# Transformer layer: adaptive modulation, gated recurrence, attention and routed expert MLPs

A Trainium2 kernel in Tile, and a series of changes to it. Each change is traced through the code, then its result is given.

The kernel normalises 256 tokens, projects them with weights split into two float32r parts, runs a gated recurrence and causal attention side by side, and sends the result through routed experts. TensorE accumulates into eight PSUM banks, held at first by the pools `psa`, `psp` and `psx`; VectorE and ScalarE evacuate the results and, with GpSimd, combine them, and weight loads go mostly through the SP queue into slots of `arena`. The tile `misc` is shared by hand: `wgt`, `rows1`, `rows2`, `prior`, `brows`, `shd`, `over` and the attention weights each take a range of its 4096 columns. Ranks of the router's prior biases choose four experts whose weights are loaded early into `place`. Recorded dependencies on overlapping accesses, together with slot counts, order the engines.

## The inputs

The reference program's inputs, by name, type and shape:

~~~text
x: float32 [1, 256, 1024]
c: float32 [1, 1024]
w_ada: float32 [1, 1024, 6144]
b_ada: float32 [1, 6144]
w_in: float32 [1, 1024, 2560]
conv_w: float32 [1, 4, 512]
conv_b: float32 [1, 512]
w_gate_a: float32 [1, 8, 64, 64]
b_gate_a: float32 [1, 8, 64]
w_gate_x: float32 [1, 8, 64, 64]
b_gate_x: float32 [1, 8, 64]
lru_lambda: float32 [1, 512]
rel_bias: float32 [32, 8]
norm_lru_g: float32 [1, 512]
norm_attn_g: float32 [1, 512]
w_out: float32 [1, 1024, 1024]
ln1_g: float32 [1, 1024]
ln1_b: float32 [1, 1024]
w_router_group: float32 [1, 1024, 4]
b_router_group: float32 [1, 4]
w_router_expert: float32 [1, 1024, 32]
b_router_expert: float32 [1, 32]
w1: float32 [1, 32, 1024, 256]
w3: float32 [1, 32, 1024, 256]
w2: float32 [1, 32, 256, 1024]
ln2_g: float32 [1, 1024]
ln2_b: float32 [1, 1024]
~~~

## The kernel

This version passes the check below. Parts that the changes do not touch are left out, as marked.

~~~python
import math
from contextlib import ExitStack
import numpy as np
import concourse.bass as bass
import concourse.tile as tile
from concourse import mybir
from concourse._compat import with_exitstack
F32 = mybir.dt.float32
F32R = mybir.dt.float32r
BF = mybir.dt.bfloat16
I32 = mybir.dt.int32
U32 = mybir.dt.uint32
AF = mybir.ActivationFunctionType
OP = mybir.AluOpType
AX = mybir.AxisListType
PSUM = bass.MemoryType.PSUM
DRAM = bass.MemoryType.DRAM
S, D = 256, 1024
H, DH = 8, 64
NE, DE = 32, 256
KD = D // 128
EPS = 1e-5
ALPHA = 2.0 ** 0.25
LRU_C = 8.0
NEG = -1e30
NB = 32
MAXD = 128
NS, RS = 4, 9
U128, U64, U32N = 7, 8, 8
UA, UB, UC = 1, 1 + U128, 1 + U128 + U64
NU = 1 + U128 + U64 + U32N
class Pack:
    def __init__(self):
        self.cols, self.at, self.n = [], {}, 0
    def put(self, name, a):
        a = np.asarray(a)
        b = np.zeros((128, a.shape[1]), np.float32)
        b[:a.shape[0]] = a
        self.at[name] = (self.n, a.shape[1])
        self.n += a.shape[1]
        self.cols.append(b)
    def array(self):
        return np.ascontiguousarray(np.concatenate(self.cols, 1))
def buckets():
    rel = np.arange(384) - 127
    n = np.maximum(rel, 0)
    half = NB // 2
    big = half + np.floor(np.log(np.maximum(n, 1) / half) / math.log(MAXD / half) * half + 1e-9).astype(int)
    bucket = np.where(n < half, n, np.minimum(big, NB - 1))
    oh = np.zeros((NB + 1, 384))
    oh[bucket, np.arange(384)] = rel >= 0
    oh[NB] = rel < 0
    return oh
def shape_constants(k):
    p = np.arange(128)
    e = np.arange(NE)
    k.put("before", (p[:, None] < p[None, :]).astype(np.float32))
    k.put("e", np.tile(e, (128, 1)))
    k.put("grp", np.tile(e // 8, (128, 1)))
    k.put("seg", np.tile(np.concatenate([(e > 0)] * 3), (128, 1)))
    k.put("p", p[:, None])
    k.put("p2", 2 * p[:, None] + np.arange(2)[None, :])
def pack_inputs(i):
# ... lines 64 to 68 left out
    a.put("iota", np.tile(p, (128, 1)))
    a.put("slot", p[:, None] + 128 * np.arange(NU)[None, :])
    a.put("ubase", np.tile(128 * np.arange(NU), (128, 1)))
    prior = np.stack([i["b_router_expert"][0], np.repeat(i["b_router_group"][0], NE // 4)])
    a.put("prow", np.tile(prior.reshape(1, -1), (128, 1)))
# ... lines 74 to 94 left out
PAR = {"cw": 0, "cb": 16, "ba": 20, "bx": 24, "lam": 28, "gl": 32, "ga": 36}
def arrays_of(inputs):
    i = {k: np.asarray(v) for k, v in inputs.items()}
    a, b, wg, rb, ln = pack_inputs(i)
    r = {k: np.ascontiguousarray(i[k]) for k in ("x", "w_ada", "w_in", "w_out", "w1", "w3", "w2")}
    r["b_ada"] = np.ascontiguousarray(i["b_ada"].reshape(12, 512))
    r["pack_a"], r["pack_b"], r["w_gate"], r["rb"], r["ln"] = a.array(), b.array(), wg, rb, ln
    return r, a.at, b.at
@with_exitstack
def layer(ctx: ExitStack, tc: tile.TileContext, at_a, at_b, x, w_ada, b_ada, w_in, w_out, w1, w3, w2,
# ... lines 105 to 108 left out
    def dump(name, ap):
        if name in dbg:
            sy.dma_start(dbg[name], ap)
    cst = ctx.enter_context(tc.tile_pool(name="cst", bufs=1))
    drm = ctx.enter_context(tc.tile_pool(name="drm", bufs=1, space=DRAM))
    ctx.enter_context(tc.manual_schedule())
    psc = ctx.enter_context(ExitStack())
    psa = psc.enter_context(tc.tile_pool(name="psa", bufs=1, space=PSUM, reuse_waits="tile"))
    psp = psc.enter_context(tc.tile_pool(name="psp", bufs=3, space=PSUM, reuse_waits="tile"))
    psx_ = ctx.enter_context(ExitStack())
    psx = psx_.enter_context(tc.tile_pool(name="psx", bufs=4, space=PSUM, side="right", reuse_waits="tile"))
    chain = ctx.enter_context(ExitStack())
    tmp = chain.enter_context(tc.tile_pool(name="tmp", bufs=2, side="right", reuse_waits="tile"))
    ch = chain.enter_context(tc.tile_pool(name="ch", bufs=1, side="right", reuse_waits="tile"))
    mox = ctx.enter_context(tc.tile_pool(name="mox", bufs=1))
    front = ctx.enter_context(ExitStack())
    misc = front.enter_context(tc.tile_pool(name="mis", bufs=1, reuse_waits="tile")).tile([128, 4096], F32, name="misc")
    early = ctx.enter_context(ExitStack())
    split_pool = early.enter_context(tc.tile_pool(name="spl", bufs=1, reuse_waits="tile"))
    ul = split_pool.tile([128, 2, KD, 256], F32R, name="ul")
    arena = cst.tile([128, 28672], F32, name="arena")
    X = arena[:, 20480:28672]
    def slot(i):
        return arena[:, i * 4096:(i + 1) * 4096]
    def t4(i):
        return X[:, 4096 + i * 1024:4096 + (i + 1) * 1024].rearrange("p (a b) -> p a b", a=4)
    turn = [0]
    def bank(pool=None):
        turn[0] += 1
        return (pool or (psx, psp)[turn[0] % 2]).tile([128, 512], F32, name="b")
    def abank():
        return psa.tile([128, 512], F32, name="a")
    xt = ch.tile([128, 2, D], F32, name="xt")
    pka = cst.tile([128, pack_a.shape[1]], F32, name="pka")
    pkb = ch.tile([128, pack_b.shape[1]], F32, name="pkb")
    wgt = misc[:, 0:1024]
    brows = misc[:, 2048:3072].rearrange("p (g n) -> p g n", g=2)
    def A(name):
        o, w = at_a[name]
        return pka[:, o:o + w]
    def K(name, rows=128):
        o, w = at_b[name]
        return pkb[:rows, o:o + w]
    def P(name, m, n=1):
        o = at_a["par"][0] + PAR[name] + m
        return pka[:, o:o + n]
# ... lines 155 to 157 left out
    def load(s, src):
        n, w = src.shape[1:]
        t = (slot(s) if isinstance(s, int) else s).rearrange("p (k n) -> p k n", k=n)
        for h in range(2):
            q = slice(h * n // 2, (h + 1) * n // 2)
            sy.dma_start(t[:, q], src[:, q])
        return t
    def load_vec(v, q, s):
        return load(s, ada[:, 4 * q:4 * q + 4, v * D:(v + 1) * D])
    def load_ada(g, q, s):
        return load(s, ada[:, 2 * q:2 * q + 2, g * 2048:(g + 1) * 2048])
    def load_win(j, s):
        return load(s, win[:, :, j * 512:(j + 1) * 512])
    def load_wo(j, s):
        return load(s, wov[:, 4 * j:4 * j + 4])
# ... lines 173 to 177 left out
    AD, W = {}, {}
# ... lines 179 to 185 left out
    negh = cst.tile([128, 2], F32, name="negh")
    ve.memset(negh, -0.5)
    ones32 = ch.tile([128, 32], F32, name="ones32")
    ve.memset(ones32, 1.0)
    avg = ch.tile([128, 1], F32, name="avg")
    ve.memset(avg, 1.0 / (32 * 512))
    inv32 = ch.tile([128, 1], F32, name="inv32")
    ve.memset(inv32, 1.0 / 32)
    onesf = ch.tile([128, 128], F32, name="onesf")
    ge.memset(onesf, 1.0)
    oneb = ch.tile([128, 128], BF, name="oneb")
    ge.memset(oneb, 1.0)
    def rstd_of(dst, var):
        ve.tensor_scalar(dst, var, EPS, None, op0=OP.add)
        ge.tensor_tensor(dst, dst, negh[:, :dst.shape[1]], op=OP.pow)
    def stats(src):
        st = tmp.tile([128, 2, 6], F32, name="bst")
        mv = tmp.tile([128, 2], F32, name="bmv", bufs=4)
        rs = tmp.tile([128, 1], F32, name="brs", bufs=4)
        for h in range(2):
            ve.bn_stats(st[:, h], src[h] if isinstance(src, (list, tuple)) else src[:, h * 512:(h + 1) * 512])
        ve.bn_aggr(mv, st)
        rstd_of(rs, mv[:, 1:2])
        return mv, rs
    sil = ch.tile([128, KD], F32, name="sil")
# ... lines 211 to 213 left out
    cd = ch.tile([128, KD, 32], F32, name="cd")
# ... lines 215 to 219 left out
    nx = ch.tile([128, 2, D], F32, name="nx")
# ... lines 221 to 228 left out
    for b in range(4):
        q = slice(2 * b, 2 * b + 2)
        n = nxT[b].rearrange("p (k t) -> p k t", k=2)
        se.activation(ul[:, 0, q], n, AF.Copy)
        ve.tensor_copy(nT[:, q], n)
        ve.tensor_sub(ul[:, 1, q], n, ul[:, 0, q])
    ve.tensor_copy(vr, pv[:H, :384])
    vrd = drm.tile([H, 384], F32, name="vrd")
    se.dma_start(vrd, vr)
    T = X[:, 0:2048].rearrange("p (h j) -> p h j", h=H)
    hb = ch.tile([128, 8], F32, name="hb")
    ge.tensor_scalar(hb, P("ba", 0, 8), 0.5, None, op0=OP.mult)
    sp = ch.tile([128, 6, 4], F32, name="sp")
# ... lines 242 to 258 left out
    cs = ch.tile([128, 2, 4], F32, name="cs")
    ge.tensor_scalar(cs[:, 0], r_, -0.5 * LRU_C, None, op0=OP.mult)
    ge.tensor_scalar(cs[:, 1], r_, 0.5 * LRU_C, None, op0=OP.mult)
    def vec_cols(v):
        pa = abank()
        for k in range(KD):
            for j in range(4):
                te.matmul(pa[32 * j:32 * j + 32, 0:256], cd[:, k], V1[v, k // 4][:, k % 4, j * 256:(j + 1) * 256],
                          start=(k == 0), stop=(k == KD - 1), skip_group_check=True, tile_position=(0, 32 * j))
        r = tmp.tile([128, 256], F32, name="row", bufs=1)
        ve.tensor_copy(r, pa[:, 0:256])
        p = bank(psp if v else psx)
        for s in range(2):
            te.matmul(p[:, s:8:2], r[:, s * 128:(s + 1) * 128], sel4, start=True, stop=True)
        return p[:, 0:8]
    mod1 = ch.tile([128, 2, 8], F32, name="mod1")
# ... lines 275 to 277 left out
    def rows_of(w, scale=None):
        units.extend((w, k, scale) for k in range(KD))
    def ahead(n):
        while len(split) < min(n, len(units)):
            w, k, scale = units[len(split)]
            t = split_pool.tile([128, 2, 512], F32R, name="w", bufs=4)
            if scale is None:
                se.activation(t[:, 0], w[:, k], AF.Copy)
                ve.tensor_sub(t[:, 1], w[:, k], t[:, 0])
            else:
                se.activation(t[:, 0], w[:, k], AF.Copy, scale=scale[:, k:k + 1])
                ve.scalar_tensor_tensor(t[:, 1], w[:, k], scale[:, k:k + 1], t[:, 0], op0=OP.mult, op1=OP.subtract)
            split.append(t)
    def half(bs, m):
        return bs[m // 2][:, (m % 2) * 256:(m % 2) * 256 + 256]
    parts3 = ((0, 0), (0, 1), (1, 0))
    def proj_T(u, pool, after=None):
        bs = [bank(pool) for _ in range(2)]
        for k in range(KD):
            ahead(u + k + 4)
            t = split[u + k]
            for m in range(4):
                for a, b in parts3:
                    te.matmul(half(bs, m), t[:, a, m * 128:(m + 1) * 128], ul[:, b, k], start=(k + m % 2 + a + b == 0),
                              stop=(k == KD - 1 and a == 1), skip_group_check=True)
            if after:
                after(k)
        return bs
    rows_of(W["x"], mod1[:, 1])
    px = proj_T(0, psp)
    W["y"] = load_win(1, 0)
    sy.dma_start(pkb, pack_b)
    rows_of(W["y"])
    p = vec_cols(0)
    ahead(9)
    W["q"] = load_win(2, 3)
    sy.dma_start(wgt, w_gate)
    ge.memset(brows[:, 0], 0.0)
    sy.dma_start(brows[0:128:32, 0], b_ada[4:8])
    AD[1, 0] = load_ada(1, 0, 1)
    ve.tensor_add(mod1[:, 0], p, A("bcol")[:, 0:8])
    shd = misc[:, 3072:3328].rearrange("p (k n) -> p k n", k=KD)
    ve.tensor_copy(shd, mod1[:, 0, :, None].to_broadcast([128, KD, 32]))
    def u_part(k):
        se.activation(ul[:, 0, k], nT[:, k], AF.Identity, scale=mod1[:, 1, k:k + 1], bias=mod1[:, 0, k:k + 1])
        (ge if k % 2 else ve).tensor_scalar(nT[:, k], nT[:, k], mod1[:, 1, k:k + 1], mod1[:, 0, k:k + 1], op0=OP.mult,
                                            op1=OP.add)
        ve.tensor_sub(ul[:, 1, k], nT[:, k], ul[:, 0, k])
    u_part(0)
    u_part(1)
    pb = bank(psx)
    for k in range(KD):
        j = k % 4
        te.matmul(pb[32 * j:32 * j + 32], shd[:, k], W["x"][:, k], start=(k < 4), stop=(k >= 4), skip_group_check=True,
                  tile_position=(0, 32 * j))
    W["k"] = load_win(3, 2)
    sy.dma_start(T, bass.AP(tensor=vrd.tensor, offset=vrd.offset, ap=[[1, 128], [384, H], [1, 256]]))
    AD[1, 1] = load_ada(1, 1, 4)
    rowx = brows[:, 1]
    xb = ch.tile([128, 4], F32, name="xb")
    xl, xc = t4(0), t4(1)
    def shift(m):
        se.activation(xl[:, m], half(px, m), AF.Identity, bias=xb[:, m:m + 1])
    def conv(m):
        se.activation(xc[:, m], xl[:, m], AF.Identity, scale=P("cw", 12 + m), bias=P("cb", m))
        for j in range(1, 4):
            ve.scalar_tensor_tensor(xc[:, m, j:], xl[:, m, :S - j], P("cw", (3 - j) * 4 + m), xc[:, m, j:],
                                    op0=OP.mult, op1=OP.add)
    def after_y(k):
        if k < 6:
            u_part(k + 2)
        if k == 0:
            se.activation(rowx, pb, AF.Copy)
        elif k == 2:
            pb2 = bank(psp)
            for j in range(4):
                te.matmul(pb2[:, j:j + 1], rowx[:, j * 128:(j + 1) * 128], inv32, start=True, stop=True)
            ve.tensor_copy(xb, pb2[:, 0:4])
        elif k < 7 and k > 2:
            shift(k - 3)
        if k > 4:
            conv(k - 5)
    rows_of(W["q"])
    py = proj_T(8, psx, after_y)
    W["v"] = load_win(4, 0)
    gy = nx[:, 1].rearrange("p (m t) -> p m t", m=4)
    for b in range(2):
        se.activation(gy[:, 2 * b:2 * b + 2].rearrange("p a b -> p (a b)"), py[b], AF.Gelu_apprx_tanh)
    trib = ch.tile([128, 128], BF, name="trib")
    ge.tensor_copy(trib, K("before"))
    prior = misc[:, 1792:1857]
    over = misc[:NE, 3456:3520].rearrange("p (a b) -> p a b", a=2)
    def compare_priors():
        row, col = prior[:, :NE], prior[:NE, 2 * NE:]
        ve.tensor_add(row, A("prow")[:, :NE], A("prow")[:, NE:])
        ve.tensor_add(col, A("pcol")[:NE, 0:1], A("pcol")[:NE, 1:2])
        ve.tensor_scalar(over[:, 0], row[:NE], col, None, op0=OP.is_lt)
        ve.scalar_tensor_tensor(over[:, 1], row[:NE], col, K("before")[:NE, :NE], op0=OP.is_equal, op1=OP.mult)
        ve.tensor_add(over[:, 0], over[:, 0], over[:, 1])
    def rank_priors():
        p = bank(psx)
        te.matmul(p[:, :NE], onesf[:NE], over[:, 0], start=True, stop=True)
        ve.tensor_copy(prior[:, NE:2 * NE], p[:, :NE])
    def early_experts():
        row, rank = prior[:, :NE], prior[:, NE:2 * NE]
        ve.tensor_scalar(stat, rank, RS - 0.5, 32.0, op0=OP.is_gt, op1=OP.mult)
        ve.scalar_tensor_tensor(stat, rank, RS + NS - 0.5, stat, op0=OP.is_lt, op1=OP.mult)
        ve.tensor_scalar(e32, rank, 32.0, -32.0 * RS, op0=OP.mult, op1=OP.add)
        eid = ch.tile([128, NS], F32, name="eid")
        for j in range(NS):
            ve.scalar_tensor_tensor(row, rank, float(RS + j), K("e"), op0=OP.is_equal, op1=OP.mult, accum_out=eid[:, j:j + 1])
        ve.tensor_scalar(eos, eid, 128.0, None, op0=OP.mult)
    stat = ch.tile([128, NE], F32, name="stat")
    e32 = ch.tile([128, NE], F32, name="e32")
    eos = ch.tile([128, NS], I32, name="eos")
    def ada_mm(g, q, pt):
        for k in range(2):
            for j in range(4):
                te.matmul(pt[32 * j:32 * j + 32], cd[:, 2 * q + k], AD[g, q][:, k, j * 512:(j + 1) * 512],
                          start=(q == 0 and k == 0), stop=(q == 3 and k == 1), skip_group_check=True, tile_position=(0, 32 * j))
    def ada_rows(pt):
        r = misc[:, 1024:1536]
        ve.tensor_add(r, pt, brows[:, 0])
        return r
    def vec_mm(v, q, pt):
        o = (v - 4) * 256
        for k in range(4):
            for j in range(4):
                te.matmul(pt[32 * j:32 * j + 32, o:o + 256], cd[:, 4 * q + k], V1[v, q][:, k, j * 256:(j + 1) * 256],
                          start=(q + k == 0), stop=(q == 1 and k == 3), skip_group_check=True, tile_position=(0, 32 * j))
    def vec_rows(v, pt):
        o = (v - 4) * 256
        r = misc[:, 1536:1792] if v == 4 else tmp.tile([128, 256], F32, name="row", bufs=1)
        ve.scalar_tensor_tensor(r, pt[:, o:o + 256], 5.0 - v, brows[:, 1, o:o + 256], op0=OP.add, op1=OP.add)
        return r
    wg = wgt.rearrange("p (m g j) -> p m g j", m=4, g=2)
    tha, thx = t4(2), t4(3)
    av, tv = t4(0), tha
    a2 = t4(1)
    hs = t4(1)
    def after_q(k):
        if k == 0:
            conv(3)
        elif k == 1:
            compare_priors()
        elif k == 3:
            pg = [[], []]
            for m in range(4):
                for g in range(2):
                    if m % 2 == 0:
                        pg[g].append(bank(psx))
                    te.matmul(half(pg[g], m), wg[:, m, g], xc[:, m], start=True, stop=True)
            for m in range(4):
                se.activation(tha[:, m], half(pg[0], m), AF.Tanh, scale=0.5, bias=hb[:, m:m + 1])
                se.activation(thx[:, m], half(pg[1], m), AF.Tanh, scale=0.5, bias=hb[:, 4 + m:5 + m])
        elif k == 5:
            exps(0)
# ... lines 435 to 441 left out
    def exps(m):
        se.activation(av[:, m], tha[:, m], AF.Exp, scale=cs[:, 0, m:m + 1], bias=cs[:, 0, m:m + 1])
    def tanhs(m):
        se.activation(tv[:, m], tha[:, m], AF.Tanh, scale=cs[:, 1, m:m + 1], bias=cs[:, 1, m:m + 1])
    def after_k(k):
        if k == 0:
# ... lines 448 to 452 left out
        elif k == 2:
            tanhs(3)
            ve.scalar_tensor_tensor(a2, a2, 1.0, tv, op0=OP.add, op1=OP.mult)
        elif k == 3:
            se.activation(a2, a2, AF.Sqrt, scale=0.25)
        elif k == 4:
            ve.tensor_mul(thx, thx, a2)
        elif k == 5:
            for m in range(4):
                ve.tensor_tensor_scan(hs[:, m], av[:, m], thx[:, m], 0.0, op0=OP.mult, op1=OP.add)
        elif k == 7:
            ve.tensor_mul(hs, hs, gy)
    def mod2_cols(o, rows):
        t = drm.tile(list(rows.shape), F32, name=f"mod2d{o}")
        sy.dma_start(t, rows)
        return lambda e: e.dma_start(mod2p[:, o], t.rearrange("a n -> (a n)").rearrange("(p k) -> p k", k=KD))
    qT = nx[:, 0].rearrange("p (m t) -> p m t", m=4)
    kT = nx[:, 1].rearrange("p (m t) -> p m t", m=4)
    pa1 = abank()
    ada_mm(1, 0, pa1)
    AD[1, 2] = load_ada(1, 2, 1)
    rows_of(W["k"])
    pq = proj_T(16, psp, after_q)
    AD[1, 3] = load_ada(1, 3, 3)
    qh = [qT[:, 2 * b:2 * b + 2].rearrange("p a b -> p (a b)") for b in range(2)]
    se.activation(qh[0], pq[0], AF.Copy, scale=DH ** -0.5)
    ve.tensor_scalar(qh[1], pq[1], DH ** -0.5, None, op0=OP.mult)
    ada_mm(1, 1, pa1)
    V1[4, 0] = load_vec(4, 0, 4)
    rows_of(W["v"])
    ge.memset(brows[:, 1], 0.0)
    sy.dma_start(brows[0:128:32, 1].rearrange("p (v n) -> p v n", v=2),
                 b_ada[8:12].rearrange("(v a) (h n) -> (a h) v n", v=2, h=2))
    pk = proj_T(24, psp, after_k)
    wo = [load_wo(0, 2)]
    ada_mm(1, 2, pa1)
    ada_mm(1, 3, pa1)
    wo.append(load_wo(1, 1))
    V1[4, 1] = load_vec(4, 1, 3)
    for b in range(2):
        se.activation(kT[:, 2 * b:2 * b + 2], pk[b].rearrange("p (a b) -> p a b", a=2)[:, :, ::-1], AF.Copy)
    rows1 = ada_rows(pa1)
    mod2p = mox.tile([128, 2, 8], F32, name="mod2p")
    mod2_cols(0, rows1[64:128:32])(sy)
    sqt = t4(0)
    AT = {}
    def heads(i, b):
        return [4 * (b // 2) + b % 2 + 2 * c for c in range(2)] if i else [b + 2 * c for c in range(4)]
    def scores(i, b, pool=None):
        n, w = (2, 256) if i else (4, 128)
        p = bank(pool)
        q3 = p.rearrange("p (a b) -> p a b", a=n)
        hh = heads(i, b)
        for c, h in enumerate(hh):
            m, r = h // 2, (h % 2) * 64
            te.matmul(q3[:, c], qT[r:r + 64, m, i * 128:(i + 1) * 128], kT[r:r + 64, m, 256 - w:256], start=True, stop=True)
        s = tmp.tile([128, 512], F32, name="s")
        z = tmp.tile([128, 12], F32, name="z")
        s3 = s.rearrange("p (a b) -> p a b", a=n)
        AT[i, b] = s3, z
        ve.tensor_tensor(s3, q3, T[:, hh[0]:hh[-1] + 1:2, 0:w], op=OP.add)
        ve.tensor_reduce(z[:, 0:n], s3, axis=AX.X, op=OP.max, negate=True)
        for c in range(n):
            se.activation(s3[:, c], s3[:, c], AF.Exp, bias=z[:, c:c + 1], accum_out=z[:, 4 + c:5 + c])
    turns = [0]
    def norm(i, b):
        s3, z = AT[i, b]
        n, w = s3.shape[1:]
        ve.reciprocal(z[:, 8:8 + n], z[:, 4:4 + n])
        at = turns[0] % 2 * 512
        turns[0] += 1
        sn = misc[:, at:at + 512].rearrange("p (a b) -> p a b", a=n)
        ve.tensor_tensor(sn, s3[:, :, ::-1], z[:, 8:8 + n, None].to_broadcast([128, n, w]), op=OP.mult)
        AT[i, b] = sn, at
    def pt(i, b):
        sn, at = AT[i, b]
        n, w = sn.shape[1:]
        p = bank()
        for c in range(n):
            for j in range(w // 128):
                o = (j * n + c) * 128
                te.transpose(p[:, o:o + 128], sn[:, c, j * 128:(j + 1) * 128], ident)
        t = misc[:, 3072 + at:3584 + at]
        se.activation(t, p, AF.Copy)
        AT[i, b] = t
    def pv_mm(i, g):
        n = 2 if i else 4
        p = bank()
        for c in range(n):
            for j in range(4 // n):
                for s in range(2):
                    h = heads(i, 2 * g + s)[c]
                    te.matmul(p[s * 64:s * 64 + 64, c * 128:c * 128 + 128], V[:, j, h * 64:(h + 1) * 64],
                              AT[i, 2 * g + s][:, (j * n + c) * 128:(j * n + c) * 128 + 128], start=(j == 0),
                              stop=(j == 4 // n - 1), skip_group_check=True, tile_position=(0, 64 * s))
        m0, o = 2 * g, i * 128
        q = p[:, 0:n * 128].rearrange("p (m t) -> p m t", m=n)
        se.activation(sqa[:, m0:m0 + n, o:o + 128], q, AF.Square)
        for m in range(n):
            ve.tensor_scalar(mT[:, 4 + m0 + m, o:o + 128], q[:, m], P("ga", m0 + m), None, op0=OP.mult)
    V = X[:, 2048:3072].rearrange("p (i d) -> p i d", i=2)
    sqa = t4(3)
    pvv = [bank(psp) for _ in range(2)]
    def v_part(k):
        ahead(32 + k + 4)
        t = split[32 + k]
        for i in range(2):
            for wa, ua in parts3:
                te.matmul(pvv[i], ul[:, ua, k, i * 128:(i + 1) * 128], t[:, wa], start=(k + wa + ua == 0),
                          stop=(k == KD - 1 and wa == 1))
    def rms_rows(sq, pool=None):
        w = sq.shape[2]
        p = bank(pool)
        for m in range(4):
            te.matmul(p[32 * m:32 * m + 32, :w], ones32, sq[:, m], start=True, stop=True, skip_group_check=True,
                      tile_position=(0, 32 * m))
        row = tmp.tile([128, 256], F32, name="row", bufs=1)[:, :w]
        se.activation(row, p[:, :w], AF.Copy)
        return row
    def rms_cols(row, r, pool=None):
        n = r.shape[1]
        p2 = bank(pool)
        for i in range(n):
            te.matmul(p2[:, i:i + 1], row[:, i * 128:(i + 1) * 128], avg, start=True, stop=True)
        rstd_of(r, p2[:, :n])
    def wo_mm(i, h, part, pool=None):
        p = bank(pool)
        for m in range(4):
            k = 4 * part + m
            te.matmul(p, mT[:, k, i * 128:(i + 1) * 128], wo[k // 4][:, k % 4, h * 512:(h + 1) * 512],
                      start=(m == 0), stop=(m == 3))
        return p
    def base(i, h):
        p = wo_mm(i, h, 0)
        sl = slice(h * 512, (h + 1) * 512)
        ve.scalar_tensor_tensor(xt[:, i, sl], p, rl[:, i:i + 1], xt[:, i, sl], op0=OP.mult, op1=OP.add)
    g1b = X[:, 3072:4096]
    for h in range(2):
        ge.partition_broadcast(g1b[:, h * 512:(h + 1) * 512], rows1[32 * h:32 * h + 1])
    for k in range(4):
        ge.tensor_mul(wo[0][:, k], wo[0][:, k], g1b)
    rl = ch.tile([128, 2], F32, name="rl")
    ra = ch.tile([128, 2], F32, name="ra")
    v_part(0)
    se.activation(sqt, hs, AF.Square)
    v_part(1)
    scores(0, 0, psx)
    v_part(2)
    v_part(3)
    row = rms_rows(sqt, psx)
    ahead(40)
    scores(0, 1, psx)
    norm(0, 0)
    v_part(4)
    V1[5, 0] = load_vec(5, 0, 0)
    rms_cols(row, rl, psx)
    for k in range(5, KD):
        v_part(k)
    for i in range(2):
        se.activation(V[:, i], pvv[i], AF.Copy)
    early.close()
    late = ctx.enter_context(tc.tile_pool(name="lat", bufs=1, reuse_waits="tile"))
    last = late.tile([128, 4096], F32, name="last")
    V1[5, 1] = load_vec(5, 1, last)
    merge = ctx.enter_context(ExitStack())
    merge_pool = merge.enter_context(tc.tile_pool(name="mrg", bufs=1, reuse_waits="tile"))
    mT = merge_pool.tile([128, 8, 256], F32, name="mT")
    lnb = merge_pool.tile([128, 2, D], F32, name="lnb")
    for k in range(4):
        ge.tensor_mul(wo[1][:, k], wo[1][:, k], g1b)
    for i in range(2):
        se.activation(xt[:, i], xt[:, i], AF.Copy, scale=ALPHA)
    for m in range(4):
        ve.tensor_scalar(mT[:, m], hs[:, m], P("gl", m), None, op0=OP.mult)
    lnr = t4(2).rearrange("p a b -> p (a b)")
    sy.dma_start(lnr[0:33:32], ln[0:2])
    pa2 = abank()
    ex = {"w1": w1[0].rearrange("e (p k) f -> (e p) (k f)", k=KD), "w3": w3[0].rearrange("e (p k) f -> (e p) (k f)", k=KD),
          "w2": w2[0].rearrange("e (p k) f -> (e p) (k f)", k=2)}
    srows = []
    def load_static(e, part):
        if not srows:
            srows.extend(nc.values_load(eos[0:1, j:j + 1], engines=[mybir.EngineType.SP], min_val=0, max_val=(NE - 1) * 128)
                         for j in range(NS))
        src = ex[("w1", "w3", "w2")[part]][bass.ds(srows[e], 128)]
        sy.dma_start(place[e][1] if part == 2 else place[e][0][:, part * 2048:(part + 1) * 2048], src)
    w2_at = [arena[:, o:o + 2048] for o in (8192, 10240, 4096, 6144, 24576, 26624)]
    place = [(slot(4), w2_at[0]), (slot(3), w2_at[1]), (slot(0), w2_at[2]), (last, w2_at[3])]
    def statics(*parts):
        for e, part in parts:
            load_static(e, part)
# ... lines 644 to 646 left out
    lg = ch.tile([128, 2, 40], F32, name="lg")
    ve.memset(lg, NEG)
    crow = ch.tile([128, 144], F32, name="crow")
    aid = ch.tile([128, 128], F32, name="aid")
    ve.tensor_scalar(aid, ident, ALPHA, None, op0=OP.mult)
    def bn(i, src):
        st = tmp.tile([128, 2, 6], F32, name="bst")
        mv = tmp.tile([128, 2], F32, name="bmv", bufs=4)
        for h in range(2):
            ve.bn_stats(st[:, h], src[:, h * 512:(h + 1) * 512])
        return st, mv
    def bn_end(st, mv):
        rs = tmp.tile([128, 1], F32, name="brs", bufs=4)
        ve.bn_aggr(mv, st)
        rstd_of(rs, mv[:, 1:2])
        return mv, rs
    def z_of(i, bs):
        st = tmp.tile([128, 2, 6], F32, name="bst")
        mv = tmp.tile([128, 2], F32, name="bmv", bufs=4)
        for h in range(2):
            sl = slice(h * 512, (h + 1) * 512)
            ve.scalar_tensor_tensor(xt[:, i, sl], bs[h], ra[:, i:i + 1], xt[:, i, sl], op0=OP.mult, op1=OP.add)
            ve.bn_stats(st[:, h], xt[:, i, sl])
        return bn_end(st, mv)
    def x2_of(i, mv, rs):
        for h in range(2):
            sl = slice(h * 512, (h + 1) * 512)
            ve.scalar_tensor_tensor(xt[:, i, sl], xt[:, i, sl], mv[:, 0:1], lnb[:, 0, sl], op0=OP.subtract, op1=OP.mult)
        for h in range(2):
            sl = slice(h * 512, (h + 1) * 512)
            ve.scalar_tensor_tensor(xt[:, i, sl], xt[:, i, sl], rs, lnb[:, 1, sl], op0=OP.mult, op1=OP.add)
    def raw_T(i):
        zT = t4(3 * i).rearrange("p a b -> p (a b)").rearrange("p (k t) -> p k t", k=KD)
        for b in range(2):
            p = bank(psp)
            for k in range(4):
                te.transpose(p[:, k * 128:(k + 1) * 128], xt[:, i, 4 * b + k::KD], ident)
            se.activation(zT[:, 4 * b:4 * b + 4], p.rearrange("p (a t) -> p a t", a=4), AF.Copy)
        return zT
    def raw_mm(i, zT):
        p = bank(psp)
        for k in range(KD):
            te.matmul(p[:, 0:36], zT[:, k], wsh[:, k, 0:36], start=(k == 0), stop=(k == KD - 1))
        return p
    def raw_end(i, p, st):
        mv, rs = st
        t = tmp.tile([128, 36], F32, name="lgr")
        ve.scalar_tensor_tensor(t, crow[:, 0:36], mv[:, 0:1], p[:, :36], op0=OP.mult, op1=OP.add)
        ve.scalar_tensor_tensor(t, t, rs, crow[:, 72:108], op0=OP.mult, op1=OP.add)
        return t
    def logits(i, t, st):
        mv, rs = st
        ve.scalar_tensor_tensor(t, crow[:, 36:72], mv[:, 0:1], t, op0=OP.mult, op1=OP.add)
        ve.scalar_tensor_tensor(lg[:, i, 0:36], t, rs, crow[:, 108:144], op0=OP.mult, op1=OP.add)
    def cols_of(v):
        return v[:, :, None].to_broadcast([128, KD, 36])
    wsd = ch.tile([128, KD, 36], F32, name="wsd")
    wsum = ch.tile([128, 144], F32, name="wsum")
    def constants():
        ve.tensor_tensor(wsh[:, :, 36:72], wr, cols_of(mod2p[:, 1]), op=OP.mult)
        ve.tensor_tensor(wsh[:, :, 0:36], wsh[:, :, 36:72], cols_of(A("lcol")[:, 0:8]), op=OP.mult)
        ve.tensor_tensor(wsh[:, :, 72:108], wsh[:, :, 36:72], cols_of(A("lcol")[:, 8:16]), op=OP.mult)
        ve.tensor_reduce(wsum[:, 0:108], wsh.rearrange("p k e -> p e k"), axis=AX.X, op=OP.add)
    def constants_mm():
        p = abank()
        te.matmul(p[:, 0:108], onesf, wsum[:, 0:108], start=True, stop=True)
        se.activation(crow[:, 0:72], p[:, 0:72], AF.Copy, scale=-1.0)
        se.activation(crow[:, 72:108], p[:, 72:108], AF.Copy)
    def constants_shift():
        ve.tensor_tensor(wsd, wr, cols_of(mod2p[:, 0]), op=OP.mult)
        ve.tensor_reduce(wsum[:, 108:144], wsd.rearrange("p k e -> p e k"), axis=AX.X, op=OP.add)
    def constants_shift_mm():
        p = bank(psp)
        te.matmul(p[:, 0:36], onesf, wsum[:, 108:144], start=True, stop=False)
        te.matmul(p[:, 0:36], onesf[0:1], K("br", 1), start=False, stop=True)
        se.activation(crow[:, 108:144], p[:, 0:36], AF.Copy)
    norm(0, 1)
    pt(0, 0)
    early_experts()
    vec_mm(4, 0, pa2)
    statics((0, 0), (0, 1))
    pt(0, 1)
    scores(1, 0)
    pv_mm(0, 0)
    scores(1, 1)
    norm(1, 0)
    base(0, 0)
    row = rms_rows(sqa[:, :, 0:128])
    vec_mm(4, 1, pa2)
    rows2 = vec_rows(4, pa2)
    read2 = mod2_cols(1, rows2[0:128:32])
    statics((1, 0), (1, 1))
    pt(1, 0)
    rms_cols(row, ra[:, 0:1])
    norm(1, 1)
    base(0, 1)
    pt(1, 1)
    scores(1, 2, psp)
    bs = [wo_mm(0, h, 1, psx) for h in range(2)]
    lnst = [z_of(0, bs)]
    norm(1, 2)
    scores(1, 3, psp)
    vec_mm(5, 0, pa2)
    statics((2, 0), (2, 1))
    read2(sy)
    pv_mm(1, 0)
    pt(1, 2)
    norm(1, 3)
    constants_shift()
    for i in range(2):
        ge.partition_broadcast(lnb[:, i], lnr[32 * i:32 * i + 1])
    base(1, 0)
    zT0 = raw_T(0)
    x2_of(0, *lnst[0])
    pt(1, 3)
    vec_mm(5, 1, pa2)
    statics((3, 0), (3, 1))
    constants_shift_mm()
    pv_mm(1, 1)
    base(1, 1)
    statics((0, 2), (1, 2))
    constants()
    row = rms_rows(sqa[:, :, 128:256], psp)
    bs = [wo_mm(1, 0, 1, psx)]
    rms_cols(row, ra[:, 1:2], psp)
    st0 = bn_end(*bn(0, x2[:, 0]))
    rows3 = vec_rows(5, pa2)
    bs.append(wo_mm(1, 1, 1, psx))
    statics((2, 2), (3, 2))
    constants_mm()
    pl0 = raw_mm(0, zT0)
    lnst.append(z_of(1, bs))
    place += [(misc, w2_at[4]), (X[:, 0:4096], w2_at[5])]
    nmr = ch.tile([128, 2], F32, name="nmr")
    def parts(i, mv, rs):
        ge.tensor_scalar(nmr[:, i:i + 1], mv[:, 0:1], rs, -1.0, op0=OP.mult, op1=OP.mult)
        se.activation(n2[:, i], x2[:, i], AF.Identity, scale=rs, bias=nmr[:, i:i + 1])
        se.activation(nhl[:, 0, i], n2[:, i], AF.Copy)
    def low_part(i):
        ge.tensor_sub(nhl[:, 1, i], n2[:, i], nhl[:, 0, i])
    psx_.close()
    accp = ctx.enter_context(tc.tile_pool(name="accp", bufs=1, space=PSUM, side="right", reuse_waits="tile"))
    acc = [[accp.tile([128, 512], F32, name=f"acc{i}{h}") for h in range(2)] for i in range(2)]
    def acc_init(i, h):
        te.matmul(acc[i][h], aid, x2[:, i, h * 512:(h + 1) * 512], start=True, stop=False, skip_group_check=True)
    g2b = mox.tile([128, D], F32, name="g2b")
    for j in range(4):
# ... lines 794 to 802 left out
    nhl = ctx.enter_context(tc.tile_pool(name="nhp", bufs=1, reuse_waits="tile")).tile([128, 2, 2, D], F32R, name="nhl")
# ... lines 804 to 808 left out
    sm = ch.tile([128, 2, 8], F32, name="sm")
    em = ch.tile([128, 2, 8], F32, name="em")
    gi = ch.tile([128, 2, 8], U32, name="gi")
    ei = ch.tile([128, 2, 8], U32, name="ei")
    mk = ch.tile([128, 2, NE], F32, name="mk")
    om = ch.tile([128, 2, 2, NE], F32, name="om")
    mb = ch.tile([128, 2, NE], BF, name="mb")
    def top(i):
        ve.max(sm[:, i], lg[:, i, NE:40])
        ve.max_index(gi[:, i], sm[:, i], lg[:, i, NE:40])
        ve.tensor_scalar(mk[:, i], K("grp"), gi[:, i, 0:1], NEG, op0=OP.not_equal, op1=OP.mult)
        ve.tensor_add(mk[:, i], mk[:, i], lg[:, i, :NE])
        ve.max(em[:, i], mk[:, i])
        ve.max_index(ei[:, i], em[:, i], mk[:, i])
        for k in range(2):
            ve.tensor_scalar(om[:, k, i], K("e"), ei[:, i, k:k + 1], None, op0=OP.is_equal)
        ve.tensor_add(mb[:, i], om[:, 0, i], om[:, 1, i])
# ... lines 826 to 828 left out
    dump("lg", lg)
    p = bank(psp)
    te.matmul(p[:, 64:96], oneb, mb[:, 0], start=True, stop=False)
    te.matmul(p[:, 64:96], oneb, mb[:, 1], start=False, stop=True)
# ... lines 833 to 835 left out
    ns = ch.tile([128, NE], F32, name="ns")
    r = ch.tile([128, NE], F32, name="r")
    blk = ch.tile([128, 3, NE], F32, name="blk")
    inc = ch.tile([128, 3, NE], F32, name="inc")
# ... lines 840 to 847 left out
    un = ch.tile([128, 2], F32, name="un")
# ... lines 849 to 856 left out
    eidc = ch.tile([128, 4], F32, name="eidc")
    jnk = ch.tile([128, NE], F32, name="jnk")
# ... lines 859 to 861 left out
    gw = ch.tile([128, 2, 2], F32, name="gw")
    gt = ch.tile([128, 2, 8], F32, name="gt")
    gs = ch.tile([128, 4, 2], F32, name="gs")
    ve.tensor_scalar(gs[:, 0], sm[:, :, 0], -1.0, None, op0=OP.mult)
    ve.tensor_sub(gs[:, 2], em[:, :, 1], em[:, :, 0])
    for i in range(2):
        se.activation(gt[:, i], lg[:, i, NE:40], AF.Exp, bias=gs[:, 0, i:i + 1], accum_out=gs[:, 1, i:i + 1])
    se.activation(gs[:, 2], gs[:, 2], AF.Exp)
    warm = ch.tile([128, 1], F32, name="warm")
    se.activation(warm, ones32[:, 0:1], AF.Silu)
    nui = mox.tile([128, 4], I32, name="nui")
    ve.tensor_copy(nui[:, 0:3], inc[:, :, NE - 1])
    ve.tensor_copy(nui[:, 3:4], un[:, 1:2])
    p2 = bank(psp)
    for a in range(3):
        te.transpose(p2[:, a * 128:(a + 1) * 128], eidc[:, a:a + 1].to_broadcast([128, 128]), ident)
    rk = ch.tile([128, 2, NE], F32, name="rk")
    ve.tensor_copy(rk, p[:, 0:64].rearrange("p (i e) -> p i e", i=2))
    exc = ch.tile([128, 3, NE], F32, name="exc")
    pl = ch.tile([128, 6, NE], F32, name="pl")
# ... lines 882 to 884 left out
    eoi = mox.tile([128, 3, 40], I32, name="eoi")
    ve.tensor_scalar(eoi, p2[:, :384].rearrange("p (a b) -> p a b", a=3)[:, :, :40], 128.0, K("p"), op0=OP.mult,
                     op1=OP.add)
    eo2 = mox.tile([128, 2, 40], I32, name="eo2")
    w2r = w2[0].rearrange("e f d -> (e f) d")
    pool_n, sync_n = {}, {}
    def count(a, m):
        for to, eng in ((pool_n, mybir.EngineType.Pool), (sync_n, mybir.EngineType.SP)):
            to[a] = nc.values_load(nui[0:1, a:a + 1], engines=[eng], min_val=0, max_val=m)
    def fetch(a, ks, at, what="132", sync=False, have=False):
        n = sync_n if sync else pool_n
        def one(k, to, name):
            if sync:
                row = nc.values_load(eoi[0:1, a, k:k + 1], engines=[mybir.EngineType.SP], min_val=0, max_val=(NE - 1) * 128)
                sy.dma_start(to, ex[name][bass.ds(row, 128)])
            else:
                at = eoi[:, a, k:k + 1] if name in ex else eo2[:, name, k:k + 1]
                ge.indirect_dma_start(out=to, out_offset=None, in_=ex.get(name, w2r),
                                      in_offset=bass.IndirectOffsetOnAxis(ap=at, axis=0),
                                      bounds_check=NE * (128 if name in ex else 256) - 1, oob_is_err=False)
        for part, name, lo in (("13", "w1", 0), ("13", "w3", 2048), ("2", "w2", 0), ("h", "w2", 0), ("h", "w2", 1024)):
            if part in what:
                for k, i in zip(ks, at):
# ... lines 908 to 952 left out
    s2 = ch.tile([128, 2, NE], F32, name="s2")
    cmp_ = ch.tile([128, 2, 2, NE], F32, name="cmp")
    def bc(a):
        return a[:, None, :].to_broadcast([128, 2, NE])
# ... lines 957 to 963 left out
    sl4 = ch.tile([128, 2, 2], F32, name="sl4")
# ... lines 965 to 967 left out
    sla = mox.tile([128, NU, 4], F32, name="sla")
# ... lines 969 to 973 left out
    oh = mox.tile([128, 2, 256], F32R, name="oh")
# ... lines 975 to 1004 left out
    mo = ctx.enter_context(tc.tile_pool(name="mo", bufs=1, side="right", reuse_waits="tile"))
    xg = [mo.tile([128, KD, 256], F32, name="xg0")]
    srow = mo.tile([128, 512], F32, name="srow")
    wrow = mo.tile([128, 512], F32, name="wrow")
# ... lines 1009 to 1011 left out
    lnr = mo.tile([128, 512], F32, name="lnr")
    for i in range(2):
        sy.dma_start(lnr[64 * i:64 * i + 33:32], ln[2 + i:3 + i].rearrange("a (h n) -> (a h) n", h=2))
    pms = [ctx.enter_context(tc.tile_pool(name=f"pm{b}", bufs=1, space=PSUM, reuse_waits="tile")) for b in range(4)]
    ring = [0, 1, 2, 3]
    xg.append(mo.tile([128, KD, 256], F32, name="xg1"))
    kept = [None]
    def mbank():
        b = next(b for b in ring if b != kept[0])
        ring.remove(b)
        ring.append(b)
        return pms[b].tile([128, 512], F32, name="m")
    G = mo.tile([128, 256], F32R, name="G")
    yh = mo.tile([128, D], F32R, name="yh")
    yl = mo.tile([128, D], F32R, name="yl")
    hh = mo.tile([128, 256], F32, name="hh")
    hT = mo.tile([128, 2, 128], F32, name="hT")
    def combine(h):
        sl = slice(h * 512, (h + 1) * 512)
        for y in (yh, yl):
            for i in range(2):
                te.matmul(acc[i][h], G[:, i * 128:(i + 1) * 128], y[:, sl], start=False, stop=False, skip_group_check=True)
    def unit(u, ng, at, x, c, then=None, before=True):
# ... lines 1035 to 1037 left out
        junk = mo.tile([128, 512], F32, name="ys", bufs=2)
        ws = mo.tile([128, 1], F32, name="ws", bufs=2)
# ... lines 1040 to 1068 left out
        for h, p in enumerate(ps):
            ys = mo.tile([128, 512], F32, name="ys", bufs=2)
# ... lines 1071 to 1079 left out
    def region(n, step, j, end, one, final=None):
        if j < end:
            with tc.If(n > step * j) as c:
                one(j)
                region(n, step, j + 1, end, one, final)
            if final:
                with c.Else():
                    final()
        elif final:
            final()
    def keep():
        kept[0] = ring[0]
    def use():
        ring.remove(kept[0])
        ring.insert(0, kept[0])
        kept[0] = None
    first()
    def once(a, n, f):
        with tc.If(sync_n[a] < n):
            f()
    def first_of_b():
        fetch(1, [5], [5], "132", True)
    def first_of_c(at, what="132", sync=True):
        fetch(2, at, at, what, sync)
# ... lines 1104 to 1110 left out
    def one128(j):
        if j > 1:
            fetch(0, [j], [5], "132", True)
        then = ([v for v in (UA + j + 1, UA + j + 2) if v < UB], 0) if j % 2 == 0 and j + 1 < U128 else None
        unit(UA + j, 1, [5], 0, 1 - j % 2, then)
        once(0, j + 2, first_of_b)
# ... lines 1117 to 1122 left out
    def one64(j):
        if j > 2:
            fetch(1, [2 * j, 2 * j + 1], [4, 5], "132", True)
        then = ([v for v in (UB + j + 1, UB + j + 2) if v < UC], 1) if j % 2 == 0 and j + 1 < U64 else None
        x, c = {1: (1, 1), 2: (0, 0)}.get(j, (1, 1 - j % 2))
        unit(UB + j, 2, [2, 3] if j == 1 else [4, 5], x, c, then)
        if j == 1:
            first_of_c([2, 3], sync=False)
        else:
            once(1, 2 * j + 3, lambda: first_of_c([4, 5]))
# ... lines 1133 to 1138 left out
    def pos(k):
        return [q % 6 for q in k]
# ... lines 1141 to 1159 left out
    nm = mo.tile([128, 1], F32, name="nm")
# ... lines 1161 to 1174 left out
def kernel(**inputs):
# ... lines 1176 to 1179 left out
    args = {n: nc.dram_tensor(f"in_{n}", a.shape, mybir.dt.from_np(a.dtype), kind="ExternalInput").ap()
            for n, a in arrays.items()}
    o = nc.dram_tensor("out", (1, S, D), F32, kind="ExternalOutput").ap()
# ... lines 1183 to 1187 left out
~~~

## The check

Each version is built for the chip and then run in the instruction-level simulator with its race detector on. The run must end, and the outputs must be finite and agree with the reference within bounds. A version can fail by a data race (a PSUM bank conflict among them), a semaphore race, a deadlock, NaN or inf, wrong values, a read of memory that it has not written, or a refusal by the build. The simulator fills memory that was never written with NaN and refuses most reads of bytes that still belong to an earlier tile. Tile gives a tile its slot at its first write; tiles of one tag take their slots in the order in which the code first writes them, while other ready work may be reordered; a deadlock over slots is found when the kernel is built.

## Change 1, to the kernel above

This one passes the check and is taken as given; some later changes start from it.

~~~diff
--- before.py
+++ after.py
@@ -408,7 +408,7 @@
     def vec_rows(v, pt):
         o = (v - 4) * 256
         r = misc[:, 1536:1792] if v == 4 else tmp.tile([128, 256], F32, name="row", bufs=1)
-        ve.scalar_tensor_tensor(r, pt[:, o:o + 256], 5.0 - v, brows[:, 1, o:o + 256], op0=OP.add, op1=OP.add)
+        ve.tensor_add(r, pt[:, o:o + 256], brows[:, 1, o:o + 256])
         return r
     wg = wgt.rearrange("p (m g j) -> p m g j", m=4, g=2)
     tha, thx = t4(2), t4(3)
@@ -492,8 +492,6 @@
     for b in range(2):
         se.activation(kT[:, 2 * b:2 * b + 2], pk[b].rearrange("p (a b) -> p a b", a=2)[:, :, ::-1], AF.Copy)
     rows1 = ada_rows(pa1)
-    mod2p = mox.tile([128, 2, 8], F32, name="mod2p")
-    mod2_cols(0, rows1[64:128:32])(sy)
     sqt = t4(0)
     AT = {}
     def heads(i, b):
@@ -586,6 +584,15 @@
         p = wo_mm(i, h, 0)
         sl = slice(h * 512, (h + 1) * 512)
         ve.scalar_tensor_tensor(xt[:, i, sl], p, rl[:, i:i + 1], xt[:, i, sl], op0=OP.mult, op1=OP.add)
+    mod2p = mox.tile([128, 2, 8], F32, name="mod2p")
+    def mod2_cols(o, rows, lo, n):
+        p = bank(psp)
+        w = 128 // n
+        for h in range(n):
+            for k in range(KD):
+                te.matmul(p[w * h:w * h + w, k:k + 1], rows[:, k::KD], sel4[:, lo + h:lo + h + 1],
+                          start=True, stop=True, skip_group_check=True, tile_position=(0, w * h))
+        se.activation(mod2p[:, o], p[:, 0:8], AF.Copy, bias=float(o))
     g1b = X[:, 3072:4096]
     for h in range(2):
         ge.partition_broadcast(g1b[:, h * 512:(h + 1) * 512], rows1[32 * h:32 * h + 1])
@@ -594,6 +601,7 @@
     rl = ch.tile([128, 2], F32, name="rl")
     ra = ch.tile([128, 2], F32, name="ra")
     v_part(0)
+    mod2_cols(0, rows1, 2, 2)
     se.activation(sqt, hs, AF.Square)
     v_part(1)
     scores(0, 0, psx)
@@ -727,14 +735,13 @@
     statics((0, 0), (0, 1))
     pt(0, 1)
     scores(1, 0)
+    constants_shift()
     pv_mm(0, 0)
     scores(1, 1)
     norm(1, 0)
     base(0, 0)
     row = rms_rows(sqa[:, :, 0:128])
     vec_mm(4, 1, pa2)
-    rows2 = vec_rows(4, pa2)
-    read2 = mod2_cols(1, rows2[0:128:32])
     statics((1, 0), (1, 1))
     pt(1, 0)
     rms_cols(row, ra[:, 0:1])
@@ -748,11 +755,10 @@
     scores(1, 3, psp)
     vec_mm(5, 0, pa2)
     statics((2, 0), (2, 1))
-    read2(sy)
     pv_mm(1, 0)
     pt(1, 2)
     norm(1, 3)
-    constants_shift()
+    rows2 = vec_rows(4, pa2)
     for i in range(2):
         ge.partition_broadcast(lnb[:, i], lnr[32 * i:32 * i + 1])
     base(1, 0)
@@ -761,6 +767,7 @@
     pt(1, 3)
     vec_mm(5, 1, pa2)
     statics((3, 0), (3, 1))
+    mod2_cols(1, rows2, 0, 4)
     constants_shift_mm()
     pv_mm(1, 1)
     base(1, 1)
~~~

## Change 2, on top of change 1

~~~diff
--- before.py
+++ after.py
@@ -365,7 +365,7 @@
         se.activation(gy[:, 2 * b:2 * b + 2].rearrange("p a b -> p (a b)"), py[b], AF.Gelu_apprx_tanh)
     trib = ch.tile([128, 128], BF, name="trib")
     ge.tensor_copy(trib, K("before"))
-    prior = misc[:, 1792:1857]
+    prior = misc[:, 3328:3393]
     over = misc[:NE, 3456:3520].rearrange("p (a b) -> p a b", a=2)
     def compare_priors():
         row, col = prior[:, :NE], prior[:NE, 2 * NE:]
@@ -462,10 +462,6 @@
                 ve.tensor_tensor_scan(hs[:, m], av[:, m], thx[:, m], 0.0, op0=OP.mult, op1=OP.add)
         elif k == 7:
             ve.tensor_mul(hs, hs, gy)
-    def mod2_cols(o, rows):
-        t = drm.tile(list(rows.shape), F32, name=f"mod2d{o}")
-        sy.dma_start(t, rows)
-        return lambda e: e.dma_start(mod2p[:, o], t.rearrange("a n -> (a n)").rearrange("(p k) -> p k", k=KD))
     qT = nx[:, 0].rearrange("p (m t) -> p m t", m=4)
     kT = nx[:, 1].rearrange("p (m t) -> p m t", m=4)
     pa1 = abank()
@@ -728,9 +724,9 @@
         te.matmul(p[:, 0:36], onesf, wsum[:, 108:144], start=True, stop=False)
         te.matmul(p[:, 0:36], onesf[0:1], K("br", 1), start=False, stop=True)
         se.activation(crow[:, 108:144], p[:, 0:36], AF.Copy)
+    early_experts()
     norm(0, 1)
     pt(0, 0)
-    early_experts()
     vec_mm(4, 0, pa2)
     statics((0, 0), (0, 1))
     pt(0, 1)
~~~

The change moves `prior` to `misc[:, 3328:3393]`, deletes the first definition of `mod2_cols`, and calls `early_experts` before `norm(0, 1)` and `pt(0, 0)`. Two things are to be checked: whether every read of `prior` in `early_experts` precedes any write of `pt` to the same columns of `misc`, and whether each call of `mod2_cols` comes after the definition that remains.

`prior` now covers columns 3328:3393 of `misc`, between `shd`, which ends at 3328, and `over`, which begins at 3456. `norm(0, 0)` is the first call of `norm`, so it takes `at` = 0 and writes columns 0:512. `pt(0, 0)` inherits that `at` and lets ScalarE write `misc[:, 3072:3584]`, a range that contains `prior`. `early_experts` stands before that call, and its VectorE instructions read the ranks at 3360:3392. The write in `pt(0, 0)` overlaps these reads and comes later in the code, so ScalarE waits for VectorE. `norm(0, 1)` takes `at` = 512 and writes 512:1024. Every read of `prior` precedes the overwrite.

The remaining `def mod2_cols(o, rows, lo, n)` stands after `base` and before `g1b`. Its calls are `mod2_cols(0, rows1, 2, 2)`, after `v_part(0)`, and `mod2_cols(1, rows2, 0, 4)`, after `statics((3, 0), (3, 1))`. Both lie further down and pass four arguments, and the tile `mod2p` is made directly above the definition, so neither call needs the deleted text.

Verdict: it passes the check.

Result: the version passed the check.

## Change 3, on top of change 1

~~~diff
--- before.py
+++ after.py
@@ -365,7 +365,7 @@
         se.activation(gy[:, 2 * b:2 * b + 2].rearrange("p a b -> p (a b)"), py[b], AF.Gelu_apprx_tanh)
     trib = ch.tile([128, 128], BF, name="trib")
     ge.tensor_copy(trib, K("before"))
-    prior = misc[:, 1792:1857]
+    prior = misc[:, 3328:3393]
     over = misc[:NE, 3456:3520].rearrange("p (a b) -> p a b", a=2)
     def compare_priors():
         row, col = prior[:, :NE], prior[:NE, 2 * NE:]
@@ -492,6 +492,8 @@
     for b in range(2):
         se.activation(kT[:, 2 * b:2 * b + 2], pk[b].rearrange("p (a b) -> p a b", a=2)[:, :, ::-1], AF.Copy)
     rows1 = ada_rows(pa1)
+    mod2p = mox.tile([128, 2, 8], F32, name="mod2p")
+    mod2_cols(0, rows1[64:128:32])(sy)
     sqt = t4(0)
     AT = {}
     def heads(i, b):
@@ -728,9 +730,9 @@
         te.matmul(p[:, 0:36], onesf, wsum[:, 108:144], start=True, stop=False)
         te.matmul(p[:, 0:36], onesf[0:1], K("br", 1), start=False, stop=True)
         se.activation(crow[:, 108:144], p[:, 0:36], AF.Copy)
+    early_experts()
     norm(0, 1)
     pt(0, 0)
-    early_experts()
     vec_mm(4, 0, pa2)
     statics((0, 0), (0, 1))
     pt(0, 1)
~~~

The change moves `prior` to `misc[:, 3328:3393]`, calls `early_experts` before `norm(0, 1)`, and adds an earlier `mod2p` tile filled through DRAM by the first `mod2_cols`. Two things are to be checked: whether the second `mod2p` tile can take the single slot of its tag from the first, and whether `early_experts` finishes with `prior` before `pt(0, 0)` writes `misc`.

`mox` has `bufs=1`, and both tiles carry the tag `mod2p`. The first tile has one access: `mod2_cols(0, rows1[64:128:32])` uses the two-argument definition, and `(sy)` runs its lambda at once, so one DMA fills `mod2p[:, 0]`. For its data that DMA depends only on the DRAM tile and `rows1`. The second tile is first written by `se.activation(mod2p[:, o], p[:, 0:8], AF.Copy, bias=float(o))`, after `v_part(0)`. It waits for the DMA, and the DMA waits for nothing of the second tile, so there is no circle and the slot passes on. `constants_shift` and `constants` look up the name when called, and read the second tile, whose halves the two later `mod2_cols` calls write.

`prior` covers 3328:3393. `norm(0, 0)` fixed `at` = 0, so `pt(0, 0)` writes `misc[:, 3072:3584]`, which covers `prior`. `early_experts` comes first in the code, and ScalarE's overlapping write must wait for VectorE's reads. `norm(0, 1)`, between them, writes only 512:1024. The ranks are consumed before they are replaced.

Verdict: it passes the check.

Result: the version passed the check.

## Change 4, to the kernel above

~~~diff
--- before.py
+++ after.py
@@ -720,13 +720,14 @@
         te.matmul(p[:, 0:36], onesf, wsum[:, 108:144], start=True, stop=False)
         te.matmul(p[:, 0:36], onesf[0:1], K("br", 1), start=False, stop=True)
         se.activation(crow[:, 108:144], p[:, 0:36], AF.Copy)
+    early_experts()
     norm(0, 1)
     pt(0, 0)
-    early_experts()
     vec_mm(4, 0, pa2)
     statics((0, 0), (0, 1))
     pt(0, 1)
     scores(1, 0)
+    constants_shift()
     pv_mm(0, 0)
     scores(1, 1)
     norm(1, 0)
~~~

The change calls `early_experts` before `norm(0, 1)` and `pt(0, 0)`, and adds a call of `constants_shift` between `scores(1, 0)` and `pv_mm(0, 0)`. Two things are to be checked: whether `mod2p[:, 0]` and `wr` are filled before the added `constants_shift` reads them, and whether the two calls of `constants_shift` leave in `wsum[:, 108:144]` the sums that `constants_shift_mm` needs.

`mod2_cols(0, rows1[64:128:32])(sy)` stores two rows of `rows1` in DRAM and loads them into `mod2p[:, 0]`. Both transfers stand before the first `scores` call, and `ve.tensor_tensor(wsd, wr, cols_of(mod2p[:, 0]), op=OP.mult)` depends on the load, so VectorE waits for it. The lines from the added call to the older one are all printed, and none names `wr` as a destination. Whatever fills `wr` for the older call therefore precedes the added one too.

Each call overwrites `wsd` and then reduces it into `wsum[:, 108:144]`; the reduction starts afresh and adds nothing to earlier contents. Between the calls `read2(sy)` writes `mod2p[:, 1]`, the other half, so both calls see the same inputs and leave the same 36 sums. Of `wsum`, `constants` writes only columns 0:108, and `constants_shift_mm` reads after the second call.

The earlier `early_experts` uses `prior` at columns 1792:1857, which lie between `rows2` and `brows`, and still writes `eos` before `statics((0, 0), (0, 1))`.

Verdict: it passes the check.

Result: the version passed the check.

## Change 5, on top of change 3

~~~diff
--- before.py
+++ after.py
@@ -365,7 +365,7 @@
         se.activation(gy[:, 2 * b:2 * b + 2].rearrange("p a b -> p (a b)"), py[b], AF.Gelu_apprx_tanh)
     trib = ch.tile([128, 128], BF, name="trib")
     ge.tensor_copy(trib, K("before"))
-    prior = misc[:, 3328:3393]
+    prior = misc[:, 1792:1857]
     over = misc[:NE, 3456:3520].rearrange("p (a b) -> p a b", a=2)
     def compare_priors():
         row, col = prior[:, :NE], prior[:NE, 2 * NE:]
@@ -408,7 +408,7 @@
     def vec_rows(v, pt):
         o = (v - 4) * 256
         r = misc[:, 1536:1792] if v == 4 else tmp.tile([128, 256], F32, name="row", bufs=1)
-        ve.tensor_add(r, pt[:, o:o + 256], brows[:, 1, o:o + 256])
+        ve.scalar_tensor_tensor(r, pt[:, o:o + 256], 5.0 - v, brows[:, 1, o:o + 256], op0=OP.add, op1=OP.add)
         return r
     wg = wgt.rearrange("p (m g j) -> p m g j", m=4, g=2)
     tha, thx = t4(2), t4(3)
@@ -730,9 +730,9 @@
         te.matmul(p[:, 0:36], onesf, wsum[:, 108:144], start=True, stop=False)
         te.matmul(p[:, 0:36], onesf[0:1], K("br", 1), start=False, stop=True)
         se.activation(crow[:, 108:144], p[:, 0:36], AF.Copy)
-    early_experts()
     norm(0, 1)
     pt(0, 0)
+    early_experts()
     vec_mm(4, 0, pa2)
     statics((0, 0), (0, 1))
     pt(0, 1)
~~~

The change returns `prior` to `misc[:, 1792:1857]`, restores the `5.0 - v` term in `vec_rows`, and calls `early_experts` after `pt(0, 0)` again. Two things are to be checked: whether `misc[:, 1792:1857]` stays unwritten by others until `early_experts` has read it, and whether one is added exactly once to `mod2p[:, 1]` across `vec_rows` and the `bias` in `mod2_cols`.

`prior` covers columns 1792:1857 of `misc`. `ada_rows` writes 1024:1536, `rows2` ends at 1792 and `brows` begins at 2048. `norm(0, 0)` and `norm(0, 1)` write within 0:1024, and `pt(0, 0)`, with `at` = 0, writes 3072:3584. None of these ranges meets `prior`, so `early_experts` reads intact ranks after `pt(0, 0)`.

`vec_rows(4, pa2)` computes the sum of `pt[:, o:o + 256]`, `5.0 - v` and `brows[:, 1, o:o + 256]`. With `v` = 4 the middle term is 1.0, so `rows2` already holds the scale plus one. `mod2_cols(1, rows2, 0, 4)` carries these rows into `p`, and `se.activation(mod2p[:, o], p[:, 0:8], AF.Copy, bias=float(o))` adds 1.0 again, because `o` is 1. `mod2p[:, 1]` therefore holds the scale plus two.

`constants` multiplies `wr` by `mod2p[:, 1]` into `wsh[:, :, 36:72]` and derives the other two blocks of `wsh` from it. `raw_mm` and `crow` build the router logits from them, so the wrong scale reaches the choice of experts and their weights.

Verdict: it gives wrong values.

Result: the version gave wrong values.

~~~text
output 0 (1, 256, 1024): relative error 1.996e-01 (under 2e-2 is asked for); farthest at (0, 182, 127): 2.598520040512085 for -0.19390869140625
~~~

## Change 6, to the kernel above

~~~diff
--- before.py
+++ after.py
@@ -365,7 +365,7 @@
         se.activation(gy[:, 2 * b:2 * b + 2].rearrange("p a b -> p (a b)"), py[b], AF.Gelu_apprx_tanh)
     trib = ch.tile([128, 128], BF, name="trib")
     ge.tensor_copy(trib, K("before"))
-    prior = misc[:, 1792:1857]
+    prior = misc[:, 3328:3393]
     over = misc[:NE, 3456:3520].rearrange("p (a b) -> p a b", a=2)
     def compare_priors():
         row, col = prior[:, :NE], prior[:NE, 2 * NE:]
~~~

The change moves `prior` from `misc[:, 1792:1857]` to `misc[:, 3328:3393]` and leaves every call where it was. Two things are to be checked: whether the columns of `prior` are disjoint from `shd` and `over` while these are in use, and whether the ranks in `prior` are intact when `early_experts` reads them after `pt(0, 0)`.

`prior` covers columns 3328:3393 of `misc`. `shd` covers 3072:3328 and `over` covers 3456:3520, so the columns of `prior` touch neither. The ranks are written correctly into `prior[:, NE:2 * NE]`, which is `misc[:, 3360:3392]`.

`norm(0, 0)` is the first call of `norm`: `turns[0]` is 0, so `at` is 0. `pt(0, 0)` then takes `misc[:, 3072 + at:3584 + at]`, columns 3072:3584, and ScalarE copies four transposed blocks of attention weights there. Columns 3360:3392 lie inside the third block. `early_experts` stands after `pt(0, 0)`, and its read overlaps that write, so VectorE waits for the copy and reads attention weights as `rank`.

These weights are exponentials divided by their sum, hence at most about 1. The test against `RS - 0.5`, which is 8.5, leaves `stat` all zero, and no value equals 9 to 12, so all four entries of `eid` and `eos` are zero. `e32` is built from the same weights. The early expert selection is wrong, and `early_experts` also writes zeros through `row` into `misc[:, 3328:3360]`, over attention weights that `pv_mm(0, 0)` reads later, so the values computed from them are wrong.

Verdict: it gives wrong values.

Result: the version gave wrong values.

~~~text
output 0 (1, 256, 1024): relative error 6.971e-02 (under 2e-2 is asked for); farthest at (0, 4, 619): -0.6663892269134521 for -2.9984824657440186
~~~

## Change 7, on top of change 2

~~~diff
--- before.py
+++ after.py
@@ -365,7 +365,7 @@
         se.activation(gy[:, 2 * b:2 * b + 2].rearrange("p a b -> p (a b)"), py[b], AF.Gelu_apprx_tanh)
     trib = ch.tile([128, 128], BF, name="trib")
     ge.tensor_copy(trib, K("before"))
-    prior = misc[:, 3328:3393]
+    prior = misc[:, 1792:1857]
     over = misc[:NE, 3456:3520].rearrange("p (a b) -> p a b", a=2)
     def compare_priors():
         row, col = prior[:, :NE], prior[:NE, 2 * NE:]
@@ -724,9 +724,9 @@
         te.matmul(p[:, 0:36], onesf, wsum[:, 108:144], start=True, stop=False)
         te.matmul(p[:, 0:36], onesf[0:1], K("br", 1), start=False, stop=True)
         se.activation(crow[:, 108:144], p[:, 0:36], AF.Copy)
-    early_experts()
     norm(0, 1)
     pt(0, 0)
+    early_experts()
     vec_mm(4, 0, pa2)
     statics((0, 0), (0, 1))
     pt(0, 1)
~~~

The change returns `prior` to `misc[:, 1792:1857]` and calls `early_experts` after `norm(0, 1)` and `pt(0, 0)` instead of before them. Two things are to be checked: whether the columns of `misc` that `norm` and `pt` write before `early_experts` are disjoint from `prior`, and whether `eos` is written before `load_static` reads it.

`norm(0, 0)` ran with `turns[0]` = 0 and wrote columns 0:512 of `misc`. `norm(0, 1)` runs with `turns[0]` = 1, so `at` is 512 and it writes 512:1024. `pt(0, 0)` uses the `at` = 0 stored in `AT[0, 0]` and writes 3072:3584. `prior` covers 1792:1857, and its ranks lie at 1824:1856. The three written ranges end at 1024 or begin at 3072, so none meets `prior`, and `early_experts` reads the ranks unchanged.

`early_experts` ends with `ve.tensor_scalar(eos, eid, 128.0, None, op0=OP.mult)`, which writes all four entries of `eos`. Only `vec_mm(4, 0, pa2)` stands between it and `statics((0, 0), (0, 1))`. The first `load_static` finds `srows` empty and loads `eos[0:1, j:j + 1]` for the four values of `j` on the SP engine. These reads follow the VectorE write in the code and overlap it, so SP waits before it takes a row number. Later calls reuse `srows`, and the row numbers are those of the chosen experts.

Verdict: it passes the check.

Result: the version passed the check.
